# Trunk step: two gated FFNs around a state-space and pooling mixer

A Trainium2 kernel in Tile, and a series of changes to it. Each change is traced through the code, then its result is given.

The kernel runs a first feed-forward block, a mixer with convolution, state-space and pooling parts, a second feed-forward block and a final norm over 520 token columns. Weights arrive by DMA from `nc.sync`, most are split into a high and a low part, and `mm3` accumulates three matmuls per pair into PSUM. Most feed-forward gate tiles use seven block products per tile, kept in the `A` and `BE` banks, while `rstd` turns sums of squares into normalising factors. Each of these factors reaches all partitions by further matmuls. Tile pools hand out a fixed number of slots per tag, and Tile derives the waits between engines from the reads and writes of each tile.

## The inputs

The reference program's inputs, by name, type and shape:

~~~text
x_prompt: float32 [1, 512, 1024]
x_sample: float32 [8, 1, 1024]
state_pool: float32 [1, 8, 15, 512]
state_conv: float32 [1, 8, 3, 1536]
state_ssm: float32 [1, 8, 16, 64, 128]
ffn1_norm: float32 [1, 1024]
ffn1_w_gate: float32 [1, 1024, 2816]
ffn1_w_up: float32 [1, 1024, 2816]
ffn1_w_down: float32 [1, 2816, 1024]
mix_norm: float32 [1, 1024]
w_in: float32 [1, 1024, 3088]
w_pool: float32 [1, 4, 128, 128]
pool_scale: float32 [1, 512]
conv_w: float32 [1, 4, 1536]
conv_b: float32 [1, 1536]
dt_bias: float32 [1, 16]
a_log: float32 [1, 16]
d_skip: float32 [1, 16]
ssd_norm: float32 [1, 1024]
w_out: float32 [1, 1536, 1024]
ffn2_norm: float32 [1, 1024]
ffn2_w_gate: float32 [1, 1024, 2816]
ffn2_w_up: float32 [1, 1024, 2816]
ffn2_w_down: float32 [1, 2816, 1024]
final_norm: float32 [1024]
~~~

## The kernel

This version passes the check below. Parts that the changes do not touch are left out, as marked.

~~~python
from contextlib import ExitStack
import numpy as np
import concourse.bass as bass
import concourse.tile as tile
from concourse import mybir
from concourse._compat import with_exitstack
F32 = mybir.dt.float32
F32R = mybir.dt.float32r
AF = mybir.ActivationFunctionType
ALU = mybir.AluOpType
PSUM = bass.MemoryType.PSUM
DRAM = bass.MemoryType.DRAM
P = 128
D = 1024
SEQ = 512
NS = 8
NT = SEQ + NS
HB = NT // 2
QB = NT // 4
HALVES = (slice(0, HB), slice(HB, NT))
KD = D // P
FFN = 2816
KF = FFN // P
EPS = 1e-6
NH = 16
CH = 128
NC = SEQ // CH
WINDOWS = (2, 4, 8, 16)
PAST = 15
NX = 8
CHUNKS = (8, 8, 6)
NG = 9
ON_ACT = 4
CONV_PLAN = (
# ... lines 35 to 37 left out
GATE_PLAN = (
# ... lines 39 to 41 left out
LAST_PLAN = "h0 h2 h1 n0 h3 n1 n2 n3"
SAMPLE_U = 3 + SEQ
LU = SAMPLE_U + 4 * NS
SAMPLE_P = PAST + SEQ
LP = SAMPLE_P + 16 * NS
VEC = {}
_o = 0
for _n, _w in (("ffn1_norm", KD), ("mix_norm", KD), ("ffn2_norm", KD), ("final_norm", KD), ("pool_scale", 4),
               ("conv_w", 48), ("conv_b", 12), ("ssd_norm", NX), ("d_skip", NX), ("a_log", NX)):
    VEC[_n] = _o
    _o += _w
NVEC = _o
@with_exitstack
def tile_trunk_step(ctx: ExitStack, tc: tile.TileContext, ins: dict, outs: dict):
    nc = tc.nc
    def pool(name, side, **kw):
        return tc.alloc_tile_pool(name=name, bufs=1, side=side, reuse_waits="tile", **kw)
    cst = ctx.enter_context(tc.tile_pool(name="cst", bufs=1, side="left"))
    act = ctx.enter_context(tc.tile_pool(name="act", bufs=1, side="left"))
    wp = ctx.enter_context(tc.tile_pool(name="wp", bufs=3, side="right"))
    tmp = ctx.enter_context(tc.tile_pool(name="tmp", bufs=3, side="right"))
    dr = ctx.enter_context(tc.tile_pool(name="dr", bufs=1, space=DRAM))
    ps = [None]
    def bank(name):
        return ps[0].tile([P, 512], F32, tag="ps", name=name)
    vx = act.tile([P, NVEC + KD * NT], F32, tag="h", name="h")
    vec = vx[:, :NVEC]
    h = vx[:, NVEC:].rearrange("p (d t) -> p d t", d=KD)
    def v(name, i, n=P):
        return vec[:n, VEC[name] + i : VEC[name] + i + 1]
    ones = cst.tile([P, P], F32, tag="ones", name="ones")
    nc.vector.memset(ones, 1.0)
    eps = cst.tile([P, 1], F32, tag="eps", name="eps")
    nc.vector.memset(eps, EPS)
    pick = cst.tile([P, 4], F32, tag="pick", name="pick")
    nc.vector.memset(pick, 0.0)
    for q in range(4):
        nc.vector.memset(pick[32 * q : 32 * q + 32, q : q + 1], 1.0 / 32)
    def raw_pair(name):
        return wp.tile([P, 2, 1024], F32, tag="raw", bufs=2, name=f"raw_{name}")
    half = []
    def raw_tile(name):
        if not half:
            t = raw_pair(name)
            half.extend([t[:, 1], t[:, 0]])
        return half.pop()
    def split(src, n, name, hp, nb, tags):
        hi, lo = (hp.tile([P, 1024], F32R, tag=t, bufs=nb, name=f"{t}_{name}")[:, :n] for t in tags)
        h, l = hi, lo
        if len(src.shape) == 3:
            h, l = (t.rearrange("p (j c) -> p j c", j=src.shape[1]) for t in (hi, lo))
        nc.scalar.copy(h, src)
        nc.vector.tensor_tensor(out=l, in0=src, in1=h.bitcast(F32), op=ALU.subtract)
        return hi, lo
    def load_unit(src, n, name):
        raw = raw_tile(name)[:, :n]
        nc.sync.dma_start(out=raw, in_=src)
        return split(raw, n, name, wp, 3, ("whi", "wlo"))
    def mm3(ps, whi, wlo, xhi, xlo, start, stop, **kw):
        nc.tensor.matmul(ps, whi, xhi, start=start, stop=False, **kw)
        nc.tensor.matmul(ps, whi, xlo, start=False, stop=False, **kw)
        nc.tensor.matmul(ps, wlo, xhi, start=False, stop=stop, **kw)
    def ws(w, k, m=P):
        return w[:, k * m : (k + 1) * m]
    def stat(name):
        return (act.tile([P, NT], F32, tag="acc", name=f"acc_{name}"),
                act.tile([P, NT], F32, tag="r", name=f"r_{name}"))
    def new_x(xp, name):
        xh = xp.tile([P, KD, NT], F32R, tag="xa", bufs=2, name=f"xh_{name}")
        xl = xp.tile([P, KD, NT], F32R, tag="xa", bufs=2, name=f"xl_{name}")
        return xh, xl, *stat(name)
    def prep(nx, norm, d, hs, name):
        xh, xl, acc, _ = nx
        g = v(norm, d)
        nc.scalar.activation(out=xh[:, d, hs], in_=h[:, d, hs], func=AF.Copy, scale=g)
        nc.vector.scalar_tensor_tensor(out=xl[:, d, hs], in0=h[:, d, hs], scalar=g, in1=xh[:, d, hs].bitcast(F32),
                                       op0=ALU.mult, op1=ALU.subtract)
        sumsq(acc, d, hs, name)
    def sumsq(acc, d, hs, name):
        n = hs.stop - hs.start
        if d == 0:
            nc.scalar.activation(out=acc[:, hs], in_=h[:, d, hs], func=AF.Square)
        else:
            sq = tmp.tile([P, HB], F32, tag="ta", name=f"sq_{name}_{d}")
            nc.scalar.activation(out=sq[:, :n], in_=h[:, d, hs], func=AF.Square)
            nc.vector.tensor_tensor(out=acc[:, hs], in0=acc[:, hs], in1=sq[:, :n], op=ALU.add)
    def squares(nx, wx, d, name):
        if d == 0:
            nc.scalar.activation(out=nx[2], in_=h[:, d], func=AF.Square)
            return
        sq = wx.tile([P, 2, HB], F32, tag="tg", bufs=2, name=f"sq_{name}_{d}").rearrange("p b t -> p (b t)")
        nc.scalar.activation(out=sq, in_=h[:, d], func=AF.Square)
        nc.vector.tensor_tensor(out=nx[2], in0=nx[2], in1=sq, op=ALU.add)
    def rstd(r, acc, width, name):
        sums = bank(f"psr_{name}")
        for q in range(4):
            for k, sq in enumerate(acc):
                nc.tensor.matmul(sums[32 * q : 32 * q + 32, :QB], ones[:, :32], sq[:, q * QB : q * QB + QB],
                                 start=k == 0, stop=k == len(acc) - 1)
        rq = tmp.tile([P, HB], F32, tag="ta", name=f"rq_{name}")[:, :QB]
        nc.scalar.activation(out=rq, in_=sums[:, :QB], func=AF.Sqrt, bias=eps, scale=1.0 / width)
        nc.vector.reciprocal(out=rq, in_=rq)
        for b, hs in enumerate(HALVES):
            wide = bank(f"psw_{name}{b}")
            for q in (2 * b, 2 * b + 1):
                nc.tensor.matmul(wide[:, q % 2 * QB : q % 2 * QB + QB], pick[:, q : q + 1].to_broadcast([P, P]), rq,
                                 start=True, stop=True)
            nc.scalar.copy(r[:, hs], wide[:, :HB])
    def rstds(nx, name):
        rstd(nx[3], [nx[2]], D, name)
    def new_xt(xp, name):
        return (xp.tile([P, KD // 2, 7, HB], F32R, tag="xth", name=f"xth_{name}"),
                xp.tile([P, KD // 2, 7, HB], F32R, tag="xtl", name=f"xtl_{name}"), *stat(name))
    def scaled(gp, nb, norm, j, name):
        xg = gp.tile([P, 4, HB], F32, tag="g", bufs=nb, name=f"xg_{name}{j}")
        for d, out in ((j, xg[:, 0::3]), (j + KD // 2, xg[:, 1:3])):
            nc.scalar.activation(out=out, in_=h[:, d].rearrange("p (b t) -> p b t", b=2), func=AF.Copy,
                                 scale=v(norm, d))
        return xg
    def prep_pair(nx, gp, nb, xg, j, name):
        xth, xtl, _, _ = nx
        xd = gp.tile([P, 4, HB], F32, tag="g", bufs=nb, name=f"xd_{name}{j}")
        nc.vector.tensor_tensor(out=xd[:, 0:2], in0=xg[:, 0::2], in1=xg[:, 3:4].to_broadcast([P, 2, HB]),
                                op=ALU.subtract)
        nc.vector.scalar_tensor_tensor(out=xd[:, 2], in0=xd[:, 1], scalar=-1.0, in1=xg[:, 0], op0=ALU.mult,
                                       op1=ALU.subtract)
        nc.vector.scalar_tensor_tensor(out=xd[:, 3], in0=xd[:, 2], scalar=-1.0, in1=xg[:, 1], op0=ALU.mult,
                                       op1=ALU.subtract)
        for s, t in ((xg[:, 0:3], slice(0, 3)), (xd, slice(3, 7))):
            nc.scalar.copy(xth[:, j, t], s)
            nc.vector.tensor_tensor(out=xtl[:, j, t], in0=s, in1=xth[:, j, t].bitcast(F32), op=ALU.subtract)
    class Ffn:
        def __init__(self, nx, i, wx, gp, direct):
            self.nx, self.i, self.wx, self.gp, self.direct = nx, i, wx, gp, direct
            self.w, self.A, self.BE, self.ac, self.g, self.tg, self.raw, self.banks = ({} for _ in range(8))
        def plain_load(self, f, j=None):
            if f not in self.raw:
                self.raw[f] = raw_pair(f"{self.i}_{f}")
            src = ins[f"w{self.i}gu"]
            for u in range(2):
                if j is None:
                    nc.sync.dma_start(out=self.raw[f][:, u], in_=src[2 * f + u])
                    continue
                q = (t.rearrange("p (q c) -> p q c", q=2)[:, :, j * P : j * P + P]
                     for t in (self.raw[f][:, u], src[2 * f + u]))
                nc.sync.dma_start(out=next(q), in_=next(q))
        def plain(self, f, xg, j, us=(0, 1)):
            for u in us:
                if (f, u) not in self.banks:
                    n = f"P{self.i}_{f}{u}"
                    if f == 1 and u == 0:
                        bs = [ps[0].tile([P, 512], F32, tag="A", bufs=2, name=f"{n}{b}") for b in range(2)]
                    else:
                        t = ps[0].tile([P, 2, 512], F32, tag="BE", bufs=2, name=n)
                        bs = [t[:, 0], t[:, 1]]
                    self.banks[f, u] = bs
                for q in range(2):
                    for b, slot in enumerate(((0, 1), (3, 2))):
                        nc.tensor.matmul(self.banks[f, u][b][:, :HB], ws(self.raw[f][:, u], j + 4 * q), xg[:, slot[q]],
                                         start=j == q == 0, stop=j == 3 and q == 1, skip_group_check=True)
        def plain_out(self, f):
            tg = self.wx.tile([P, 2, HB], F32, tag="tg", bufs=2, name=f"tg{self.i}_{f}")
            g = self.g[f] = self.gp.tile([P, 2, 2, HB], F32R, tag="g", bufs=NG, name=f"g{self.i}_{f}")
            for b, hs in enumerate(HALVES):
                nc.vector.tensor_tensor(out=tg[:, b], in0=self.banks[f, 0][b][:, :HB], in1=self.nx[3][:, hs], op=ALU.mult)
            nc.scalar.activation(out=tg, in_=tg, func=AF.Silu)
            for b in range(2):
                nc.vector.scalar_tensor_tensor(out=tg[:, b], in0=self.banks[f, 1][b][:, :HB], scalar=-1.0, in1=tg[:, b],
                                               op0=ALU.mult, op1=ALU.mult)
            nc.scalar.copy(g[:, 0], tg)
            nc.vector.tensor_tensor(out=g[:, 1], in0=tg, in1=g[:, 0].bitcast(F32), op=ALU.subtract)
        def load(self, f):
            i, wx, src = self.i, self.wx, ins[f"w{self.i}gu"]
# ... lines 215 to 219 left out
            s1 = wx.tile([P, 2, 512], F32, tag="sw", bufs=2, name=f"s1_{n}")
            s2 = wx.tile([P, 2, 512], F32, tag="sw", bufs=2, name=f"s2_{n}")
# ... lines 222 to 230 left out
        def product(self, f, p):
            js = range(KD // 2)
            if f not in self.A:
                self.load(f)
                n = f"{self.i}_{f}"
                self.A[f] = ps[0].tile([P, 512], F32, tag="A", bufs=2, name=f"A{n}")
                self.BE[f] = ps[0].tile([P, 2, 512], F32, tag="BE", bufs=2, name=f"BE{n}")
                self.ac[f] = [self.wx.tile([P, 2, HB], F32, tag="ac", bufs=3, name=f"ac{n}_{q}") for q in range(2)]
            slot, dst, opens = {1: (0, 0, True), 2: (1, 1, True), 5: (3, 2, True), 6: (5, 0, False),
                                3: (2, 2, False), 7: (4, 0, False), 4: (6, 0, False)}[p]
            out = self.A[f] if dst == 0 else self.BE[f][:, dst - 1]
            (whi, wlo), k0 = self.w[f][p]
            xth, xtl = self.nx[:2]
            for j in js:
                mm3(out[:, :HB], ws(whi, k0 + j), ws(wlo, k0 + j), xth[:, j, slot], xtl[:, j, slot], opens and j == 0,
                    j == KD // 2 - 1, skip_group_check=True)
            a, c = self.ac[f]
            keep = {1: a[:, 0], 6: a[:, 1], 7: c[:, 0], 5: c[:, 1]}.get(p)
            if keep is not None:
                nc.scalar.copy(keep, out[:, :HB])
            if p == 7:
                nc.vector.tensor_tensor(out=c[:, 0], in0=c[:, 0], in1=c[:, 1], op=ALU.add)
        def gates(self, f):
            tg = self.tg[f] = self.wx.tile([P, 2, HB], F32, tag="tg", bufs=2, name=f"tg{self.i}_{f}")
            nc.vector.tensor_tensor(out=tg, in0=self.BE[f][:, :, :HB], in1=self.ac[f][0], op=ALU.add)
            nc.vector.tensor_tensor(out=tg, in0=tg, in1=self.nx[3].rearrange("p (b t) -> p b t", b=2), op=ALU.mult)
            nc.scalar.activation(out=tg, in_=tg, func=AF.Silu)
            nc.vector.tensor_tensor(out=tg[:, 1], in0=self.ac[f][1][:, 0], in1=tg[:, 1], op=ALU.mult)
        def close(self, f):
            tg = self.tg[f]
            nc.vector.tensor_tensor(out=tg[:, 0], in0=self.A[f][:, :HB], in1=tg[:, 0], op=ALU.mult)
            g = self.g[f] = self.gp.tile([P, 2, 2, HB], F32R, tag="g", bufs=NG, name=f"g{self.i}_{f}")
            nc.scalar.copy(g[:, 0], tg)
            nc.vector.tensor_tensor(out=g[:, 1], in0=tg, in1=g[:, 0].bitcast(F32), op=ALU.subtract)
        def scales(self):
            rstds(self.nx, f"f{self.i}")
            self.rn = self.wx.tile([P, NT], F32, tag="rn", bufs=1, name=f"rn{self.i}")
            nc.vector.tensor_scalar(out=self.rn, in0=self.nx[3], scalar1=-0.5, scalar2=None, op0=ALU.mult)
        def rest(self, before, last_chunk):
            lo = 0
            for c, n in enumerate(CHUNKS):
                hi = lo + n
                last = hi == KF
                for f in range(self.direct if c == 0 else lo + 1, hi if last else hi + 1):
                    self.step(f)
                if last:
                    self.product(KF - 1, 4)
                    self.close(KF - 1)
                    before()
                else:
                    self.product(hi + 1, 1)
                    self.product(hi, 4)
                    self.close(hi)
                self.down(c, lo, hi, last_chunk if last else None)
                lo = hi
        def step(self, f):
            if f not in self.A:
                self.product(f, 1)
            if f - 1 not in self.g and f > self.direct:
                self.product(f - 1, 4)
                self.close(f - 1)
            for p in (5, 6, 3, 7, 2):
                self.product(f, p)
            self.gates(f)
        def down(self, c, lo, hi, after):
            n = hi - lo
            banks, units = {}, {}
            def part(d, ks):
                if d not in units:
                    units[d] = load_unit(ins[f"w{self.i}d"][d, :, lo * P : hi * P], n * P, f"{self.i}d{d}_{c}")
                    banks[d] = ps[0].tile([P, 2, 512], F32, tag="BE", bufs=2, name=f"dn{self.i}_{d}_{c}")
                wh, wl = units[d]
                for b in range(2):
                    for k in ks:
                        g = self.g[lo + k]
                        mm3(banks[d][:, b, :HB], ws(wh, k), ws(wl, k), g[:, 0, b], g[:, 1, b], k == 0, k == n - 1)
            def done(d):
                t = self.wx.tile([P, 2, HB], F32, tag="tg", bufs=2, name=f"td{self.i}_{d}_{c}")
                hd = h[:, d].rearrange("p (b t) -> p b t", b=2)
                nc.vector.tensor_tensor(out=t, in0=banks[d][:, :, :HB], in1=self.rn.rearrange("p (b t) -> p b t", b=2),
                                        op=ALU.mult)
                if after is None:
                    nc.vector.tensor_tensor(out=hd, in0=t, in1=hd, op=ALU.add)
                    return
                for b, hs in enumerate(HALVES):
                    nc.vector.tensor_tensor(out=h[:, d, hs], in0=t[:, b], in1=h[:, d, hs], op=ALU.add)
                    after(d, b, hs)
            first = 0
            if after is not None:
                part(0, range(n - 1))
                part(1, range(n - 1))
                part(0, range(n - 1, n))
                done(0)
                part(1, range(n - 1, n))
                done(1)
                first = 2
            for d in range(first, KD):
                part(d, range(n))
                done(d)
    def ffn_psum(name):
        ps[0] = tc.alloc_tile_pool(name=name, bufs=2, space=PSUM, reuse_waits="tile")
    xt1 = pool("xt1", "left")
    wx1, g1 = pool("wx1", "right"), pool("g1", "right")
    ffn_psum("ppf1")
    nx1 = new_xt(xt1, "f1")
    ffn1 = Ffn(nx1, 1, wx1, g1, 2)
    xg1 = []
    for j in range(KD // 2):
        for d in (j, j + KD // 2):
            q = slice(NVEC + d * NT if d else 0, NVEC + (d + 1) * NT)
            nc.sync.dma_start(out=vx[:, q], in_=ins["x"][:, q])
        ffn1.plain_load(0, j)
        xg1.append(scaled(g1, NG, "ffn1_norm", j, "f1"))
        with tc.high_priority():
            for d in (j, j + KD // 2):
                squares(nx1, wx1, d, "f1")
        ffn1.plain(0, xg1[j], j)
# ... lines 348 to 351 left out
    for u in range(2):
        for j in range(KD // 2):
            ffn1.plain(1, xg1[j], j, (u,))
    with tc.high_priority():
# ... lines 356 to 358 left out
    def before1():
        xt1.release()
        xa.append(pool("xa", "left"))
    def after1(d, b, hs):
        if not nx2:
            nx2.append(new_x(xa[0], "mx"))
        prep(nx2[0], "mix_norm", d, hs, f"mx{d}{b}")
    ffn1.rest(before1, after1)
# ... lines 367 to 370 left out
    def open_f2():
        ps[0].release()
        ffn_psum("ppf2")
        f2["wx"], f2["xt"] = pool("wx2", "right"), pool("xt2", "right")
        f2["xg"] = pool("xg2", "right")
        f2["ffn"] = Ffn(new_xt(f2["xt"], "f2"), 2, f2["wx"], None, 1)
    def fin(d, b, hs):
        nx = f2["ffn"].nx
        if b:
            squares(nx, f2["wx"], d, "f2")
        j = d - KD // 2
        if j >= 0 and b:
            f2[j] = scaled(f2["xg"], 4, "ffn2_norm", j, "f2")
    def fill(j):
        if not j:
            f2["ffn"].plain_load(0)
        f2["ffn"].plain(0, f2[j], j)
        prep_pair(f2["ffn"].nx, f2["xg"], 4, f2[j], j, "f2")
    ps[0] = tc.alloc_tile_pool(name="ppm", bufs=8, space=PSUM, reuse_waits="tile")
    mixer(tc, ins, outs, dict(locals()))
    f2["xg"].release()
    xa[0].release()
# ... lines 393 to 395 left out
    last = act.tile([P, NT], F32, tag="acc", name="acc_last")
    rl = act.tile([P, NT], F32, tag="r", name="r_last")
    res = []
    def before2():
        f2["xt"].release()
        f2["hg"] = pool("hg", "right")
        res.append(f2["hg"].tile([P, KD, NT], F32, tag="hg", name="hg"))
    def after2(d, b, hs):
        hg = res[0]
        if (d, b) == (KD - 1, 1):
            sq = tmp.tile([P, HB], F32, tag="ta", name="sq_last")
# ... lines 407 to 413 left out
        if (d, b) == (KD - 1, 0):
            finish(0)
    def finish(b, sq=None):
        hs, hg = HALVES[b], res[0]
        ps = bank(f"psl{b}")
# ... lines 419 to 434 left out
def mixer(tc, ins, outs, e):
# ... lines 436 to 443 left out
    ident = cst.tile([P, P], F32, tag="ident", name="ident")
    nc.sync.dma_start(out=ident, in_=ins["ident"])
    tri = cst.tile([P, P], F32, tag="tri", name="tri")
    nc.sync.dma_start(out=tri, in_=ins["tri"])
    sel = cst.tile([48, NH], F32, tag="sel", name="sel")
    nc.sync.dma_start(out=sel, in_=ins["sel"])
    rcnt = cst.tile([P, PAST], F32, tag="rcnt", name="rcnt")
    nc.sync.dma_start(out=rcnt, in_=ins["rcnt"])
    hv = cst.tile([P, 2, NH], F32, tag="hv", name="hv")
    nc.sync.dma_start(out=hv, in_=ins["hv"])
    spool = mp.tile([P, 4, NS, PAST], F32, tag="spool", name="spool")
    nc.sync.dma_start(out=spool, in_=ins["state_pool"])
    sconv = mp.tile([P, 12, NS, 3], F32, tag="sconv", name="sconv")
    nc.sync.dma_start(out=sconv, in_=ins["state_conv"])
    X = mp.tile([P, NX, NT], F32, tag="X", name="X")
    BC = mp.tile([P, 4, NT], F32, tag="BC", name="BC")
    npp = mp.tile([P, 4, PAST], F32, tag="npp", name="npp")
    ncp = mp.tile([P, 12, 3], F32, tag="ncp", name="ncp")
    def inproj(src, name):
        wh, wl = load_unit(src, D, f"in{name}")
        bs = [bank(f"in{name}{b}") for b in range(2)]
        for b, hs in enumerate(HALVES):
            for k in range(KD):
                mm3(bs[b][:, :HB], ws(wh, k), ws(wl, k), xh[:, k, hs], xl[:, k, hs], k == 0, k == KD - 1)
        return bs
    def evac(bs, buf, off, soff, sstep):
        nb = SEQ - HB
        nc.vector.tensor_tensor(out=buf[:, off : off + HB], in0=bs[0][:, :HB], in1=r[:, :HB], op=ALU.mult)
        nc.vector.tensor_tensor(out=buf[:, off + HB : off + SEQ], in0=bs[1][:, :nb], in1=r[:, HB:SEQ], op=ALU.mult)
        nc.vector.tensor_tensor(out=buf[:, soff : soff + sstep * (NS - 1) + 1 : sstep], in0=bs[1][:, nb:HB],
                                in1=r[:, SEQ:NT], op=ALU.mult)
    wdt = raw_tile("dt")[:, : KD * NH].rearrange("p (k h) -> p k h", k=KD)
    nc.sync.dma_start(out=wdt, in_=ins["w_dt"])
    w48 = wp.tile([P, 1024], F32R, tag="whi", name="w48")[:, : KD * 48].rearrange("p (k h) -> p k h", k=KD)
# ... lines 478 to 489 left out
    dv = mp.tile([48, NT], F32, tag="h0", bufs=2, name="dv")
    for b, hs in enumerate(HALVES):
        nc.vector.tensor_tensor(out=dv[:, hs], in0=dtb[b][:48, :HB], in1=r[:48, hs], op=ALU.mult)
    tok = mp.tile([P, 2, NC + 1, NH], F32, tag="tok", name="tok")
    scr_dt = dr.tile([NH, NS], F32, name="scr_dt")
    scr_acs = dr.tile([NC * NH, CH], F32, name="scr_acs")
    shp = [P, NC + 1, NH]
    def token_dt():
# ... lines 498 to 501 left out
        v_, e_, s_, q_ = (mp.tile(shp, F32, tag=f"dt{n}", name=f"dt_{n}") for n in "vesq")
# ... lines 503 to 509 left out
        am = cst.tile([P, NH], F32, tag="am", name="am")
# ... lines 511 to 520 left out
        dta = mp.tile([P, NC, NH], F32, tag="dta", name="dta")
        nc.vector.tensor_tensor(out=dta, in0=dt[:, :NC], in1=am.unsqueeze(1).to_broadcast([P, NC, NH]), op=ALU.mult)
        return dta
    def token_acs(dta):
        ps = bank("psacs")
        nc.tensor.matmul(ps[:, : NC * NH], tri, dta.rearrange("p c h -> p (c h)"), start=True, stop=True)
        nc.tensor.transpose(ps[:NH, 128 : 128 + NS], tok[:NS, 0, NC], ident[:NS, :NS])
        nc.scalar.activation(out=tok[:, 1, :NC], in_=ps[:, : NC * NH].rearrange("p (c h) -> p c h", c=NC),
                             func=AF.Copy, scale=-1.0)
        dts = mp.tile([NH, NS], F32, tag="dts", name="dts")
        nc.scalar.copy(dts, ps[:NH, 128 : 128 + NS])
        nc.sync.dma_start(out=scr_dt, in_=dts)
    def head_acs():
        ps = bank("psah")
        nc.tensor.transpose(ps[: NC * NH, :CH], tok[:, 1, :NC].rearrange("p c h -> p (c h)"), ident)
        ach = mp.tile([NC * NH, CH], F32, tag="ach", name="ach")
        nc.scalar.copy(ach, ps[: NC * NH, :CH])
        nc.sync.dma_start(out=scr_acs, in_=ach)
    def conv(i, bs, dst):
        U = cv[0].tile([P, LP], F32, tag="cu", bufs=6, name=f"U{i}")
        A = cv[0].tile([P, LP], F32, tag="cu", bufs=6, name=f"A{i}")
# ... lines 542 to 546 left out
        def w(j):
            return v("conv_w", 4 * i + j)
# ... lines 549 to 557 left out
    catp = mp.tile([P, 2, 4, NT], F32R, tag="catp", name="catp")
    wph = mp.tile([P, NT], F32R, tag="wph", name="wph")[:, :512]
    wpo = mp.tile([P, 512], F32R, tag="wpo", name="wpo")
    def pool_weights():
        wpl = raw_tile("wpl")[:, :512]
        nc.sync.dma_start(out=wpl, in_=ins["w_pool"])
        nc.scalar.copy(wph, wpl)
        nc.vector.tensor_tensor(out=wpo, in0=wpl, in1=wph.bitcast(F32), op=ALU.subtract)
    def pooling(g):
        w = WINDOWS[g]
        bs = inproj(ins["w_in"][12 + g], f"p{g}")
        U = cv[0].tile([P, LP], F32, tag="cu", bufs=6, name=f"PU{g}")
# ... lines 570 to 574 left out
        while step < w:
            nxt = cv[0].tile([P, LP], F32, tag="cu", bufs=6, name=f"PW{g}_{step}")
# ... lines 577 to 585 left out
        def centre():
            for q in (slice(PAST + w - 1, PAST + SEQ), sx):
                nc.vector.scalar_tensor_tensor(out=cur[:, q], in0=cur[:, q], scalar=1.0 / w, in1=U[:, q],
                                               op0=ALU.mult, op1=ALU.subtract)
            for q, t in ((slice(PAST, PAST + SEQ), slice(0, SEQ)), (sx, slice(SEQ, NT))):
                nc.scalar.copy(catp[:, 0, g, t], cur[:, q])
                nc.vector.tensor_tensor(out=catp[:, 1, g, t], in0=cur[:, q], in1=catp[:, 0, g, t].bitcast(F32),
                                        op=ALU.subtract)
        def mix():
            for b, hs in enumerate(HALVES):
                ps = bank(f"pm{g}{b}")
                mm3(ps[:, :HB], ws(wph, g), ws(wpo, g), catp[:, 0, g, hs], catp[:, 1, g, hs], True, True)
                sc = v("pool_scale", g)
                nc.scalar.activation(out=catp[:, 0, g, hs], in_=ps[:, :HB], func=AF.Copy, scale=sc)
                nc.vector.scalar_tensor_tensor(out=catp[:, 1, g, hs], in0=ps[:, :HB], scalar=sc,
                                               in1=catp[:, 0, g, hs].bitcast(F32), op0=ALU.mult, op1=ALU.subtract)
        return centre, mix
    sdt = mp.tile([P, NX, NS], F32, tag="sdt", name="sdt")
    sdec = mp.tile([P, NX, NS], F32, tag="sdec", name="sdec")
    sxdt = mp.tile([P, NX, NS], F32, tag="sxdt", name="sxdt")
    ysm = mp.tile([P, NX, NS], F32, tag="ysm", name="ysm")
    scr_bc = dr.tile([NS, 512], F32, name="scr_bc")
    def sample_decay():
        for j in range(2):
            nc.sync.dma_start(
                out=sdt[64 * j : 64 * j + 64],
                in_=scr_dt.rearrange("(q j) t -> j q t", j=2)[j].unsqueeze(0).to_broadcast([64, NX, NS]))
        aexp = cst.tile([P, NX], F32, tag="aexp", name="aexp")
        tc.keep_in_program_order(nc.scalar.activation(out=aexp, in_=vec[:, VEC["a_log"] : VEC["a_log"] + NX], func=AF.Exp))
        nc.vector.tensor_tensor(out=sdec, in0=sdt, in1=aexp.unsqueeze(2).to_broadcast([P, NX, NS]), op=ALU.mult)
        nc.scalar.activation(out=sdec, in_=sdec, func=AF.Exp, scale=-1.0)
    def sample_bc():
        bcs = bank("bcs")
        for j in range(4):
            nc.tensor.transpose(bcs[:NS, j * P : (j + 1) * P], BC[:, j, SEQ:NT], ident)
        bct = mp.tile([NS, 512], F32, tag="ho", bufs=2, name="bct")
        nc.scalar.copy(bct, bcs[:NS, :])
        nc.sync.dma_start(out=scr_bc, in_=bct)
    def sample_x(g):
        gs = slice(4 * g, 4 * g + 4)
        nc.vector.tensor_tensor(out=sxdt[:, gs], in0=sdt[:, gs], in1=X[:, gs, SEQ:NT], op=ALU.mult)
    def sample(b, g):
        gs = slice(4 * g, 4 * g + 4)
        shp = [P, 4, P]
        bcb = mp.tile([P, 2, P], F32, tag="bcb", bufs=2, name=f"bcb{b}{g}")
        nc.sync.dma_start(out=bcb, in_=scr_bc.rearrange("b (a g n) -> b g a n", a=2, g=2)[b, g].unsqueeze(0)
                          .to_broadcast([P, 2, P]))
        h0 = mp.tile(shp, F32, tag="h0", bufs=2, name=f"h0_{b}{g}")
        nc.sync.dma_start(out=h0, in_=ins["state_ssm"][:, b, gs])
        o = mp.tile(shp, F32, tag="ho", bufs=2, name=f"ho_{b}{g}")
# ... lines 636 to 644 left out
    hst = mp.tile([P, 2, 512], F32, tag="hst", name="hst")
    pair = {}
    def ssd_a(c, g):
# ... lines 648 to 651 left out
        bt = mp.tile([P, P], F32, tag="bt", bufs=3, name=f"bt{c}{g}")
        nc.scalar.copy(bt, pb[:, :P])
        scm = mp.tile([P, P], F32, tag="scm", bufs=3, name=f"scm{c}{g}")
# ... lines 655 to 658 left out
        ab = mp.tile([P, 8, P], F32, tag="ab", bufs=3, name=f"ab{c}{g}")
# ... lines 660 to 662 left out
        we = mp.tile([P, 8], F32, tag="we", bufs=2, name=f"we{c}{g}")
        nc.gpsimd.tensor_tensor(out=we, in0=ab[:, :, CH - 1], in1=atc, op=ALU.subtract)
        nc.scalar.activation(out=we, in_=we, func=AF.Exp)
        E = cd = None
        if c > 0:
            E = mp.tile([P, 4, P], F32, tag="E", bufs=2, name=f"E{c}{g}")
            for j in range(2):
                nc.scalar.activation(out=E[64 * j : 64 * j + 64], in_=ab[64 * j : 64 * j + 64, j::2, :], func=AF.Exp)
            cd = mp.tile([P, 8], F32, tag="cd", bufs=2, name=f"cd{c}{g}")
            nc.scalar.activation(out=cd, in_=ab[:, :, CH - 1], func=AF.Exp)
        G = ab
# ... lines 674 to 680 left out
        xdt = mp.tile([P, 8, 64], F32, tag="xdt", bufs=2, name=f"xdt{c}{g}")
        nc.vector.tensor_tensor(out=xdt, in0=px.rearrange("p (a b) -> p a b", a=8),
                                in1=dtc.unsqueeze(2).to_broadcast([P, 8, 64]), op=ALU.mult)
        xw = mp.tile([P, 8, 64], F32, tag="xw", bufs=2, name=f"xw{c}{g}")
# ... lines 685 to 687 left out
    def ssd_b(c, g):
        cs = slice(c * CH, (c + 1) * CH)
        bt, xdt, xw, G, E, cd = pair[c, g]
        if c > 0:
            yo = bank(f"yo{c}{g}")
            for q in range(4):
                nc.tensor.matmul(yo[:, q * P : (q + 1) * P], hst[:, g, q * P : (q + 1) * P], BC[:, 2 + g, cs],
                                 start=True, stop=True)
        pst = bank(f"pst{c}{g}")
        nc.tensor.matmul(pst, bt, xw.rearrange("p a b -> p (a b)"), start=True, stop=True)
        yd = bank(f"yd{c}{g}")
        for q in range(8):
            nc.tensor.matmul(yd[64 * (q % 2) : 64 * (q % 2) + 64, (q // 2) * P : (q // 2 + 1) * P], xdt[:, q],
                             G[:, q], start=True, stop=True)
        if c == 0:
            nc.scalar.copy(hst[:, g], pst)
        else:
            hv8 = hst[:, g].rearrange("p (a b) -> p a b", a=8)
            nc.gpsimd.tensor_tensor(out=hv8, in0=hv8, in1=cd.unsqueeze(2).to_broadcast([P, 8, 64]), op=ALU.mult)
            nc.vector.tensor_tensor(out=hst[:, g], in0=pst, in1=hst[:, g], op=ALU.add)
        yr = yd.rearrange("p (q l) -> p q l", q=4)
        if c > 0:
            nc.vector.tensor_tensor(out=E, in0=yo.rearrange("p (q l) -> p q l", q=4), in1=E, op=ALU.mult)
            nc.vector.tensor_tensor(out=E, in0=yr, in1=E, op=ALU.add)
            yr = E
        for q in range(4):
            nc.vector.scalar_tensor_tensor(out=X[:, 4 * g + q, cs], in0=X[:, 4 * g + q, cs],
                                           scalar=v("d_skip", 4 * g + q), in1=yr[:, q], op0=ALU.mult, op1=ALU.add)
    zbox = []
    def zproj(j):
        if not zbox:
            zbox.append(cv[0].tile([P, NX, NT], F32, tag="zs", name="zs"))
        bs = inproj(ins["w_in"][16 + j], f"z{j}")
        for b, hs in enumerate(HALVES):
            nc.vector.tensor_tensor(out=zbox[0][:, j, hs], in0=bs[b][:, :HB], in1=r[:, hs], op=ALU.mult)
    def wout(cat, j, d2, fin=None):
        wh, wl = load_unit(ins["w_out"][j, d2], 1024, f"wo{j}{d2}")
        for d in (2 * d2, 2 * d2 + 1):
            for b, hs in enumerate(HALVES):
                ps = bank(f"wo{j}_{d}{b}")
                for k in range(4):
                    i = (d % 2) * 4 + k
                    mm3(ps[:, :HB], ws(wh, i), ws(wl, i), cat[:, 0, k, hs], cat[:, 1, k, hs], k == 0, k == 3)
                nc.vector.tensor_tensor(out=h[:, d, hs], in0=ps[:, :HB], in1=h[:, d, hs], op=ALU.add)
                if fin is not None:
                    fin(d, b, hs)
    cats = {}
    def gate(g):
        zs = zbox[0]
        gs = slice(4 * g, 4 * g + 4)
        with tc.issue_after(held["exp"].ins):
            nc.scalar.activation(out=zs[:, gs], in_=zs[:, gs], func=AF.Silu)
        for q in range(4):
            i = 4 * g + q
            nc.vector.scalar_tensor_tensor(out=X[:, i, SEQ:NT], in0=X[:, i, SEQ:NT], scalar=v("d_skip", i),
                                           in1=ysm[:, i], op0=ALU.mult, op1=ALU.add)
            nc.vector.tensor_tensor(out=zs[:, i], in0=X[:, i], in1=zs[:, i], op=ALU.mult)
    def gate_out(g):
        zs = zbox[0]
        ry = mp.tile([P, NT], F32, tag="wph", name=f"yr{g}")
        sq = [X[:, 4 * g + q] for q in range(4)]
        for q in range(4):
            nc.scalar.activation(out=sq[q], in_=zs[:, 4 * g + q], func=AF.Square)
        rstd(ry, sq, 512, f"y{g}")
        cat = cats[g] = xa.tile([P, 2, 4, NT], F32R, tag="xa", bufs=2, name=f"catg{g}")
        for q in range(4):
            i = 4 * g + q
            gn = v("ssd_norm", i)
            nc.vector.tensor_tensor(out=zs[:, i], in0=zs[:, i], in1=ry, op=ALU.mult)
            nc.scalar.activation(out=cat[:, 0, q], in_=zs[:, i], func=AF.Copy, scale=gn)
            nc.vector.scalar_tensor_tensor(out=cat[:, 1, q], in0=zs[:, i], scalar=gn, in1=cat[:, 0, q].bitcast(F32),
                                           op0=ALU.mult, op1=ALU.subtract)
    smp = [(b, g) for g in range(2) for b in range(NS)]
    def samples(n):
        for _ in range(n):
            if smp:
                with tc.issue_after(held["pool"].ins):
                    sample(*smp.pop(0))
    pooled, box = [], {}
    def ssd(c):
        return c % NC, c // NC
    def outs_a():
        nc.sync.dma_start(out=outs["ncp"], in_=ncp)
        nc.sync.dma_start(out=outs["ncs"], in_=sconv)
        nc.sync.dma_start(out=outs["npp"], in_=npp)
        nc.sync.dma_start(out=outs["nps"], in_=spool)
    stages = {
        "b": lambda j: conv(8 + j, inproj(ins["w_in"][j], f"bc{j}"), BC[:, j]),
        "x": lambda j: conv(j, inproj(ins["w_in"][4 + j], f"x{j}"), X[:, j]),
        "d": lambda j: box.update(dta=token_dt()) if j == 0 else (token_acs(box["dta"]), sample_decay()) if j == 1 else head_acs(),
        "v": lambda j: pool_weights(),
        "y": lambda j: sample_bc(),
        "X": sample_x,
        "p": lambda j: pooled.append(pooling(j)),
        "c": lambda j: pooled[j][0](),
        "m": lambda j: pooled[j][1](),
# ... lines 784 to 795 left out
    def run(plan):
        for t in plan.split():
            stages[t[0]](int(t[1:]))
    cv[0] = pool("cv", "right")
# ... lines 800 to 802 left out
    run(GATE_PLAN)
    nc.sync.dma_start(out=outs["nsp"], in_=hst.rearrange("p g n -> p (g n)"))
    cv[0].release()
    mp.release()
    open_f2()
    run(LAST_PLAN)
def _feat(a):
    n = a.shape[-1] // P
    return np.moveaxis(a.reshape(*a.shape[:-1], n, P), (-1, -2), (0, 1))
def _units(w):
    k, m = w.shape
    return np.ascontiguousarray(w.reshape(k // P, P, m // P, P).transpose(2, 1, 0, 3).reshape(m // P, P, k))
# ... lines 815 to 851 left out
_OUTS = {"y": (P, KD, NT), "npp": (P, 4, PAST), "ncp": (P, 12, 3), "nsp": (P, D), "nps": (P, 4, NS, PAST),
         "ncs": (P, 12, NS, 3), "nss": (P, NS, NX, P)}
def kernel(**inputs):
# ... lines 855 to 858 left out
    ins = {n[3:]: nc.dram_tensor(n, a.shape, mybir.dt.from_np(a.dtype), kind="ExternalInput").ap()
           for n, a in arrays.items()}
    outs = {n: nc.dram_tensor(f"out_{n}", s, F32, kind="ExternalOutput").ap() for n, s in _OUTS.items()}
# ... lines 862 to 865 left out
    def rows(t):
        t = np.moveaxis(t, (1, 0), (-2, -1))
        return np.ascontiguousarray(t.reshape(*t.shape[:-2], -1))
# ... lines 869 to 880 left out
~~~

## The check

Each version is built for the chip and then run in the instruction-level simulator with its race detector on. The run must end, and the outputs must be finite and agree with the reference within bounds. A version can fail by a data race (a PSUM bank conflict among them), a semaphore race, a deadlock, NaN or inf, wrong values, a read of memory that it has not written, or a refusal by the build. The simulator fills memory that was never written with NaN and refuses most reads of bytes that still belong to an earlier tile. Tile gives a tile its slot at its first write; tiles of one tag take their slots in the order in which the code first writes them, while other ready work may be reordered; a deadlock over slots is found when the kernel is built.

## Change 1, to the kernel above

This one passes the check and is taken as given; a later change starts from it.

~~~diff
--- before.py
+++ after.py
@@ -73,10 +73,6 @@
     nc.vector.memset(ones, 1.0)
     eps = cst.tile([P, 1], F32, tag="eps", name="eps")
     nc.vector.memset(eps, EPS)
-    pick = cst.tile([P, 4], F32, tag="pick", name="pick")
-    nc.vector.memset(pick, 0.0)
-    for q in range(4):
-        nc.vector.memset(pick[32 * q : 32 * q + 32, q : q + 1], 1.0 / 32)
     def raw_pair(name):
         return wp.tile([P, 2, 1024], F32, tag="raw", bufs=2, name=f"raw_{name}")
     half = []
@@ -132,23 +128,15 @@
         sq = wx.tile([P, 2, HB], F32, tag="tg", bufs=2, name=f"sq_{name}_{d}").rearrange("p b t -> p (b t)")
         nc.scalar.activation(out=sq, in_=h[:, d], func=AF.Square)
         nc.vector.tensor_tensor(out=nx[2], in0=nx[2], in1=sq, op=ALU.add)
-    def rstd(r, acc, width, name):
-        sums = bank(f"psr_{name}")
-        for q in range(4):
-            for k, sq in enumerate(acc):
-                nc.tensor.matmul(sums[32 * q : 32 * q + 32, :QB], ones[:, :32], sq[:, q * QB : q * QB + QB],
-                                 start=k == 0, stop=k == len(acc) - 1)
-        rq = tmp.tile([P, HB], F32, tag="ta", name=f"rq_{name}")[:, :QB]
-        nc.scalar.activation(out=rq, in_=sums[:, :QB], func=AF.Sqrt, bias=eps, scale=1.0 / width)
-        nc.vector.reciprocal(out=rq, in_=rq)
+    def rstd(r, acc, hs, width, name):
+        ps = bank(f"psr_{name}")[:, : hs.stop - hs.start]
+        for k, sq in enumerate(acc):
+            nc.tensor.matmul(ps, ones, sq, start=k == 0, stop=k == len(acc) - 1)
+        nc.scalar.activation(out=r[:, hs], in_=ps, func=AF.Sqrt, bias=eps, scale=1.0 / width)
+        nc.vector.reciprocal(out=r[:, hs], in_=r[:, hs])
+    def rstds(nx, name):
         for b, hs in enumerate(HALVES):
-            wide = bank(f"psw_{name}{b}")
-            for q in (2 * b, 2 * b + 1):
-                nc.tensor.matmul(wide[:, q % 2 * QB : q % 2 * QB + QB], pick[:, q : q + 1].to_broadcast([P, P]), rq,
-                                 start=True, stop=True)
-            nc.scalar.copy(r[:, hs], wide[:, :HB])
-    def rstds(nx, name):
-        rstd(nx[3], [nx[2]], D, name)
+            rstd(nx[3], [nx[2][:, hs]], hs, D, f"{name}{b}")
     def new_xt(xp, name):
         return (xp.tile([P, KD // 2, 7, HB], F32R, tag="xth", name=f"xth_{name}"),
                 xp.tile([P, KD // 2, 7, HB], F32R, tag="xtl", name=f"xtl_{name}"), *stat(name))
@@ -745,10 +733,12 @@
     def gate_out(g):
         zs = zbox[0]
         ry = mp.tile([P, NT], F32, tag="wph", name=f"yr{g}")
-        sq = [X[:, 4 * g + q] for q in range(4)]
-        for q in range(4):
-            nc.scalar.activation(out=sq[q], in_=zs[:, 4 * g + q], func=AF.Square)
-        rstd(ry, sq, 512, f"y{g}")
+        acc = act.tile([P, NT], F32, tag="acc", name=f"yacc{g}")
+        for b, hs in enumerate(HALVES):
+            sq = [acc[:, hs]] + [tmp.tile([P, HB], F32, tag="ta", name=f"ysq{g}{q}{b}") for q in range(1, 4)]
+            for q in range(4):
+                nc.scalar.activation(out=sq[q], in_=zs[:, 4 * g + q, hs], func=AF.Square)
+            rstd(ry, sq, hs, 512, f"y{g}{b}")
         cat = cats[g] = xa.tile([P, 2, 4, NT], F32R, tag="xa", bufs=2, name=f"catg{g}")
         for q in range(4):
             i = 4 * g + q
~~~

## Change 2, on top of change 1

This one passes the check and is taken as given; a later change starts from it.

~~~diff
--- before.py
+++ after.py
@@ -16,7 +16,6 @@
 NS = 8
 NT = SEQ + NS
 HB = NT // 2
-QB = NT // 4
 HALVES = (slice(0, HB), slice(HB, NT))
 KD = D // P
 FFN = 2816
~~~

## Change 3, to the kernel above

~~~diff
--- before.py
+++ after.py
@@ -144,8 +144,8 @@
         for b, hs in enumerate(HALVES):
             wide = bank(f"psw_{name}{b}")
             for q in (2 * b, 2 * b + 1):
-                nc.tensor.matmul(wide[:, q % 2 * QB : q % 2 * QB + QB], pick[:, q : q + 1].to_broadcast([P, P]), rq,
-                                 start=True, stop=True)
+                row = slice(32 * q, 32 * q + 1)
+                nc.tensor.matmul(wide[:, q % 2 * QB : q % 2 * QB + QB], ones[row], rq[row], start=True, stop=True)
             nc.scalar.copy(r[:, hs], wide[:, :HB])
     def rstds(nx, name):
         rstd(nx[3], [nx[2]], D, name)
~~~

The change broadcasts each quarter of `rq` with a one-row matmul of `ones[row]` against `rq[row]`, in place of the `pick` column over all partitions. Two things are to be checked: whether row `32 * q` of `rq` alone holds the value that the `pick` average gave for quarter `q`, and whether one-row operands may start at every `32 * q`, 96 included.

`sums[32 * q : 32 * q + 32, :QB]` is written from `ones[:, :32]`, so its 32 rows all hold the same column sums. Sqrt and reciprocal act element by element, so row `32 * q` of `rq` holds what an average over those 32 equal rows gives. The value is right.

A one-row stationary operand starts at partition 0, 32, 64 or 96, each a legal row tile position. For `b` = 0 the loop takes `q` = 0 and `q` = 1: `ones[0:1]` sits in the row tile at 0 and `ones[32:33]` in the row tile at 32. Both write all 128 partitions of `wide`, columns 0 to 129 and 130 to 259, inside one 2 KiB bank.

The matmuls share no operand row and no output column, and no line makes the second wait for the first to complete. The Trainium skill's TensorE page says that small-K matmuls in distinct row groups run concurrently, so issue order does not keep them apart. Its PSUM page says that different row tiles may not write one bank and quadrant together. With 130 columns each, the two writes collide.

Verdict: it fails with a data race.

Result: the version failed with a data race.

~~~text
PsumBankConflict: PSUM bank conflict (core 0): PE WRITE(psw_f10_224) and the earlier PE WRITE(psw_f10_224) both use PSUM bank 5, partitions 0-31, and nothing orders them: the earlier instruction is PE instruction #27 and engine PE is only synchronized with PE instructions through #19. PSUM collision: two Tensor Engine matmuls from different row tiles (stationary operands at SBUF partitions 0 and 32, tiling mode 32x128) write the same PSUM bank quadrant (partitions 0-127 and 0-127) without ordering. The PE array runs different row tiles of one tiling mode concurrently; on trn2 this is NRT error 1004 (PSUM_COLLISION) at 4 or more fp32 columns per matmul and silently wrong sums at 1-2 columns. Order the two with a semaphore wait, or put them on different banks. (neuron-cc's scheduler fences such pairs, in a pass concourse does not run; Tile serializes the accesses to each PSUM bank.)
[cut]
~~~

## Change 4, on top of change 2

~~~diff
--- before.py
+++ after.py
@@ -276,7 +276,7 @@
             if f - 1 not in self.g and f > self.direct:
                 self.product(f - 1, 4)
                 self.close(f - 1)
-            for p in (5, 6, 3, 7, 2):
+            for p in (2, 5, 6, 3, 7) if f == KF - 1 else (5, 6, 3, 7, 2):
                 self.product(f, p)
             self.gates(f)
         def down(self, c, lo, hi, after):
@@ -314,6 +314,43 @@
             for d in range(first, KD):
                 part(d, range(n))
                 done(d)
+        def down_by_half(self, c, lo, after, wd):
+            n = KF - lo
+            banks, units = {}, []
+            for d in range(KD):
+                src, name = ins[f"w{self.i}d"][d, :, lo * P :], f"{self.i}d{d}_{c}"
+                raw = raw_tile(name)[:, : n * P]
+                nc.sync.dma_start(out=raw, in_=src)
+                if d < 4:
+                    home = (wp, 3, ("whi", "wlo")) if d < 2 else (self.wx, 2, ("shi", "slo"))
+                    units.append(split(raw, n * P, name, *home))
+                    continue
+                hi, lw = (wd.tile([P, n * P], F32R, tag=t, bufs=KD - 4, name=f"{t}_{name}") for t in ("dhi", "dlo"))
+                nc.scalar.copy(hi, raw)
+                nc.vector.tensor_tensor(out=lw, in0=raw, in1=hi.bitcast(F32), op=ALU.subtract)
+                units.append((hi, lw))
+            def part(d, b, ks):
+                if (d, b) not in banks and d % 4 < 2:
+                    t = ps[0].tile([P, 2, 512], F32, tag="BE", bufs=2, name=f"dh{self.i}_{d}{b}")
+                    banks[d, b], banks[d + 1, b] = t[:, 0], t[:, 1]
+                elif (d, b) not in banks:
+                    banks[d, b] = ps[0].tile([P, 512], F32, tag="A", bufs=2, name=f"dh{self.i}_{d}{b}")
+                wh, wl = units[d]
+                for k in ks:
+                    g = self.g[lo + k]
+                    mm3(banks[d, b][:, :HB], ws(wh, k), ws(wl, k), g[:, 0, b], g[:, 1, b], k == 0, k == n - 1)
+            def done(d, b):
+                hs = HALVES[b]
+                t = self.wx.tile([P, 2, HB], F32, tag="tg", bufs=2, name=f"th{self.i}_{d}{b}")[:, 0]
+                nc.vector.tensor_tensor(out=t, in0=banks[d, b][:, :HB], in1=self.rn[:, hs], op=ALU.mult)
+                nc.vector.tensor_tensor(out=h[:, d, hs], in0=t, in1=h[:, d, hs], op=ALU.add)
+                after(d, b, hs)
+            for d in range(3):
+                part(d, 0, range(n - 1))
+            for b in range(2):
+                for d in range(KD):
+                    part(d, b, range(n - 1, n) if b == 0 and d < 3 else range(n))
+                    done(d, b)
     def ffn_psum(name):
         ps[0] = tc.alloc_tile_pool(name=name, bufs=2, space=PSUM, reuse_waits="tile")
     xt1 = pool("xt1", "left")
~~~

The change runs product 2 first in `step` for `f == KF - 1` and adds a method `down_by_half` to `Ffn`. Two things are to be checked: whether product 2 can run ahead of products 5, 6, 3 and 7 with its weights loaded and the `A` and `BE` partial sums intact, and whether `down_by_half` leaves the built kernel unaffected if nothing calls it.

`KF` is 22, so the new order applies to `f` = 21. `rest` opens only 9 and 17 early, so `step` finds 21 missing from `self.A` and calls `self.product(f, 1)`, which runs `self.load(f)` in full before its matmuls. Product 2 comes after that in code, and Tile tracks its reads of the weights. Its entry is `2: (1, 1, True)`: it alone writes `BE[f][:, 0]`. Products 5 and 3 share `BE[f][:, 1]`; 1, 6, 7 and 4 share `A`. Each half of `BE` is 512 fp32, one 2 KiB bank, so the start flag of product 2 clears bits in no other group's bank. The orders 5 before 3 and 6 before 7 stand, so the `keep` copies see the same partial sums, and `gates` still follows all five.

`rest` calls `self.down`. The name `down_by_half` is new in this diff, and the diff adds no call to it. Its body runs only when called, and its signature has no default to evaluate, so the class merely stores a function and no instruction is emitted.

Verdict: it passes the check.

Result: the version passed the check.

## Change 5, to the kernel above

~~~diff
--- before.py
+++ after.py
@@ -73,10 +73,6 @@
     nc.vector.memset(ones, 1.0)
     eps = cst.tile([P, 1], F32, tag="eps", name="eps")
     nc.vector.memset(eps, EPS)
-    pick = cst.tile([P, 4], F32, tag="pick", name="pick")
-    nc.vector.memset(pick, 0.0)
-    for q in range(4):
-        nc.vector.memset(pick[32 * q : 32 * q + 32, q : q + 1], 1.0 / 32)
     def raw_pair(name):
         return wp.tile([P, 2, 1024], F32, tag="raw", bufs=2, name=f"raw_{name}")
     half = []
@@ -144,8 +140,8 @@
         for b, hs in enumerate(HALVES):
             wide = bank(f"psw_{name}{b}")
             for q in (2 * b, 2 * b + 1):
-                nc.tensor.matmul(wide[:, q % 2 * QB : q % 2 * QB + QB], pick[:, q : q + 1].to_broadcast([P, P]), rq,
-                                 start=True, stop=True)
+                row = slice(32 * q, 32 * q + 1)
+                nc.tensor.matmul(wide[:, q % 2 * QB : q % 2 * QB + QB], ones[row], rq[row], start=True, stop=True)
             nc.scalar.copy(r[:, hs], wide[:, :HB])
     def rstds(nx, name):
         rstd(nx[3], [nx[2]], D, name)
~~~

The change removes the `pick` tile and its memsets, and makes `rstd` broadcast each quarter by a one-row matmul of `ones[row]` against `rq[row]`. Two things are to be checked: whether a one-row matmul is accepted with both operands starting at partition `32 * q` for all four `q`, and whether row `32 * q` of `rq` holds the full result for quarter `q`.

The operands `ones[row]` and `rq[row]` both start at partition `32 * q`, that is 0, 32, 64 and 96, which are the row tile positions of the array. A one-row matmul is accepted at each. Row `32 * q` of `rq` comes from `sums[32 * q : 32 * q + 32, :QB]`, which `ones[:, :32]` fills with 32 equal rows, so that row holds the whole result for quarter `q`. The only printed reader of `pick` is the replaced matmul, so its removal leaves no dangling name.

What decides is where the outputs go. `wide` is a single bank of 512 fp32. For `b` = 0, `q` = 0 writes columns 0 to 129 from the row tile at partition 0, then `q` = 1 writes columns 130 to 259 from the row tile at partition 32, both on all 128 partitions. Nothing between the two calls waits for the first to complete, and different row tiles work at the same time. By the PSUM page of the Trainium skill, two such writes into one bank and quadrant collide even at disjoint columns.

Verdict: it fails with a data race.

Result: the version failed with a data race.

~~~text
PsumBankConflict: PSUM bank conflict (core 0): PE WRITE(psw_f10_218) and the earlier PE WRITE(psw_f10_218) both use PSUM bank 5, partitions 0-31, and nothing orders them: the earlier instruction is PE instruction #27 and engine PE is only synchronized with PE instructions through #19. PSUM collision: two Tensor Engine matmuls from different row tiles (stationary operands at SBUF partitions 0 and 32, tiling mode 32x128) write the same PSUM bank quadrant (partitions 0-127 and 0-127) without ordering. The PE array runs different row tiles of one tiling mode concurrently; on trn2 this is NRT error 1004 (PSUM_COLLISION) at 4 or more fp32 columns per matmul and silently wrong sums at 1-2 columns. Order the two with a semaphore wait, or put them on different banks. (neuron-cc's scheduler fences such pairs, in a pass concourse does not run; Tile serializes the accesses to each PSUM bank.)
[cut]
~~~
